# A change to a kernel

A Trainium2 kernel in raw Bass. Each change is traced through the code before it is run; then its result is given, and at the end why.

## The inputs

From the reference program:

~~~python
D_MODEL = 1024
BATCH = 1
SEQ = 512
DEPTH = 1
DEC_BATCH = 1
DEC_SEQ = 1024
PAST_LEN = 128
MIX_DIM = D_MODEL
POOL_WINDOWS = (2, 4, 8, 16)
N_POOL_GROUPS = len(POOL_WINDOWS)
POOL_DIM = MIX_DIM // 2
POOL_GROUP_DIM = POOL_DIM // N_POOL_GROUPS
N_HEADS = 8
QK_NOPE_DIM = 64
QK_ROPE_DIM = 32
V_HEAD_DIM = 64
ATTN_DIM = N_HEADS * V_HEAD_DIM
Q_LORA_RANK = 384
KV_LORA_RANK = 256
ROPE_THETA = 10000.0
Q_BLOCK = 128
IN_PROJ_DIM = POOL_DIM + Q_LORA_RANK + KV_LORA_RANK + QK_ROPE_DIM
N_EXPERTS = 16
CAPACITY_FACTOR = 2
FFN_HIDDEN = 512
LN_EPS = 1e-5
RMS_EPS = 1e-6
DEEPNORM_ALPHA = (2.0 * DEPTH) ** 0.25
DEEPNORM_BETA = (8.0 * DEPTH) ** -0.25
kernel_name = "hybrid_pool_mla_expert_choice_encoder"
_drawn_inputs = setup_inputs
def setup_inputs(seed: int = 0) -> dict:
    key = jax.random.key(seed)
    ks = jax.random.split(key, 24)
    f32 = jnp.float32
    L = DEPTH
    def nrm(k, shape, scale):
        return jax.random.normal(k, shape, f32) * scale
    return {
        "x_prompt": jax.random.normal(ks[0], (BATCH, SEQ, D_MODEL), f32),
        "x_sample": jax.random.normal(ks[1], (DEC_BATCH, DEC_SEQ, D_MODEL), f32),
        "ln_in_g": 1.0 + nrm(ks[2], (D_MODEL,), 0.02),
        "ln_in_b": nrm(ks[3], (D_MODEL,), 0.02),
        "w_in": nrm(ks[4], (L, D_MODEL, IN_PROJ_DIM), D_MODEL ** -0.5),
        "w_pool": nrm(ks[5], (L, N_POOL_GROUPS, POOL_GROUP_DIM, POOL_GROUP_DIM), POOL_GROUP_DIM ** -0.5),
        "pool_scale": 1.0 + nrm(ks[6], (L, POOL_DIM), 0.1),
        "q_norm_g": 1.0 + nrm(ks[7], (L, Q_LORA_RANK), 0.02),
        "w_uq": nrm(ks[8], (L, Q_LORA_RANK, N_HEADS * (QK_NOPE_DIM + QK_ROPE_DIM)), Q_LORA_RANK ** -0.5),
        "kv_norm_g": 1.0 + nrm(ks[9], (L, KV_LORA_RANK), 0.02),
        "w_ukv": nrm(ks[10], (L, KV_LORA_RANK, N_HEADS * (QK_NOPE_DIM + V_HEAD_DIM)), KV_LORA_RANK ** -0.5),
        "w_o": nrm(ks[11], (L, MIX_DIM, D_MODEL), MIX_DIM ** -0.5 * DEEPNORM_BETA),
        "ln1_g": 1.0 + nrm(ks[12], (L, D_MODEL), 0.02),
        "ln1_b": nrm(ks[13], (L, D_MODEL), 0.02),
        "w_router": nrm(ks[14], (L, D_MODEL, N_EXPERTS), D_MODEL ** -0.5),
        "w_gate": nrm(ks[15], (L, N_EXPERTS, D_MODEL, FFN_HIDDEN), D_MODEL ** -0.5),
        "w_up": nrm(ks[16], (L, N_EXPERTS, D_MODEL, FFN_HIDDEN), D_MODEL ** -0.5),
        "w_down": nrm(ks[17], (L, N_EXPERTS, FFN_HIDDEN, D_MODEL), FFN_HIDDEN ** -0.5 * DEEPNORM_BETA),
        "ln2_g": 1.0 + nrm(ks[18], (L, D_MODEL), 0.02),
        "ln2_b": nrm(ks[19], (L, D_MODEL), 0.02),
    }
def setup_inputs(seed=0):
    import zlib
    import numpy as np
    out = dict(_drawn_inputs(seed))
    spreads = {}
    factors = {'ln_in_b': 2.879,
     'q_norm_g': 8.0,
     'kv_norm_g': 8.0,
     'ln2_g': 24.351,
     'ln2_b': 23.88,
     'pool_scale': 4.472,
     'ln1_g': 2.677,
     'ln1_b': 3.73}
    for name, (base, spread) in spreads.items():
        noise = np.random.default_rng([zlib.crc32(name.encode()), seed]).standard_normal(out[name].shape)
        drawn = base * np.exp(spread * noise) if base else spread * noise
        out[name] = __import__('jax').numpy.asarray(drawn.astype(out[name].dtype))
    for name, factor in factors.items():
        out[name] = (out[name] * factor).astype(out[name].dtype)
    return out
~~~

## The kernel

This version passes the check below. Parts that the changes do not touch are left out, as marked.

~~~python
from contextlib import ExitStack
import concourse.bass as bass
from concourse import mybir
import numpy as np
F32, F32R, U32, I32 = mybir.dt.float32, mybir.dt.float32r, mybir.dt.uint32, mybir.dt.int32
ALU, ACT, AX = mybir.AluOpType, mybir.ActivationFunctionType, mybir.AxisListType
P = 128
D = 1024
S_SAMPLE, S_PROMPT = 1024, 512
T = S_SAMPLE + S_PROMPT
N_TILES = T // P
SAMPLE_TILES = S_SAMPLE // P
POOL_WINDOWS = (2, 4, 8, 16)
POOL_DIM, GROUP = 512, 128
N_HEADS, NOPE, ROPE, V_DIM = 8, 64, 32, 64
QK = NOPE + ROPE
Q_RANK, KV_RANK = 384, 256
IN_DIM = POOL_DIM + Q_RANK + KV_RANK + ROPE
N_EXPERTS, FFN = 16, 512
CAP_SAMPLE, CAP_PROMPT = 2 * S_SAMPLE // N_EXPERTS, 2 * S_PROMPT // N_EXPERTS
# ... lines 21 to 23 left out
KD = D // P
QT_, KVT_ = Q_RANK // P, KV_RANK // P
class Scope:
    def __init__(self, nc, ctx):
        self.nc, self.ctx, self.sems = nc, ctx, []
    def sb(self, name, shape, dt=F32):
        return self.ctx.enter_context(self.nc.sbuf_tensor(name, shape, dt))
    def ps(self, name, shape=(P, 512)):
        return self.ctx.enter_context(self.nc.psum_tensor(name, list(shape), F32))
    def sem(self, name):
        self.sems.append(self.ctx.enter_context(self.nc.semaphore(name)))
        return self.sems[-1]
    def clear_semaphores(self):
        with self.nc.Block() as block:
            @block.gpsimd
            def _(pool):
# ... lines 40 to 43 left out
    for n, after in zip(numbers, numbers[1:] + [None]):
# ... lines 45 to 47 left out
def three_passes(nc, out, a_hi, a_lo, b_hi, b_lo, first, last):
    nc.tensor.matmul(out, a_hi, b_hi, start=first, stop=False)
    nc.tensor.matmul(out, a_hi, b_lo, start=False, stop=False)
    return nc.tensor.matmul(out, a_lo, b_hi, start=False, stop=last)
def wait_carrier(nc, cell):
    nc.vector.memset(cell[:, :], 0.0)
def f32(ap):
    return ap.bitcast(F32)
def phase_project(nc, ident, dram):
    with ExitStack() as ctx:
        m = Scope(nc, ctx)
        x_in = m.sb("x_in", [P, 2, D])
        x0 = m.sb("x0", [P, 2, D])
# ... lines 61 to 68 stand in the diff
        rstd = m.sb("ln_rstd", [P, 2])
        half_neg = m.sb("minus_half", [P, 2])
        eps = m.sb("eps_ln_rms_rms", [P, 3])
        carrier = m.sb("wait_carrier", [P, 1])
# ... lines 73 to 78 left out
        q_g, kv_g = m.sb("q_norm_gain", [P, QT_]), m.sb("kv_norm_gain", [P, KVT_])
        qT, kvT = m.sb("qT", [P, QT_, 2 * P]), m.sb("kvT", [P, KVT_, 2 * P])
        kvT_hi, kvT_lo = m.sb("kvT_hi", [P, 2, KVT_, P], F32R), m.sb("kvT_lo", [P, 2, KVT_, P], F32R)
        krT = m.sb("krT", [P, 2 * P])
        uT = m.sb("uT", [P, 4, 2 * P])
        v_out = m.sb("v_out", [P, 2, 512])
        ps_tr = [m.ps(f"ps_transpose{b}") for b in range(2)]
        ps_lat = [m.ps(f"ps_lat{b}") for b in range(2)]
        ps_u = [m.ps(f"ps_u{b}") for b in range(2)]
# ... lines 88 to 94 stand in the diff
        x_centred, x_scaled, x0_done = m.sem("a_x_centred"), m.sem("a_x_scaled"), m.sem("a_x0_done")
        x0_stored = [m.sem(f"a_x0_stored{s}") for s in range(2)]
        tr_done, tr_hi_done, tr_lo_done = m.sem("a_tr_done"), m.sem("a_tr_hi_done"), m.sem("a_tr_lo_done")
        lat_done, sq_done, rms_eps, rms_done = m.sem("a_lat_done"), m.sem("a_sq_done"), m.sem("a_rms_eps"), m.sem("a_rms_done")
# ... lines 99 to 101 left out
        kr_copied, kv_hi_done, kv_lo_done = m.sem("a_kr_copied"), m.sem("a_kv_hi_done"), m.sem("a_kv_lo_done")
        v_done, v_copied = m.sem("a_v_done"), m.sem("a_v_copied")
        v_stored = [m.sem(f"a_v_stored{s}") for s in range(2)]
        q_stored, kv_stored, kr_stored = m.sem("a_q_stored"), m.sem("a_kv_stored"), m.sem("a_kr_stored")
# ... lines 106 to 112 stand in the diff
        @block.sync
# ... lines 114 to 140 stand in the diff
                return dram[name][t * P:(t + 1) * P, :]
            def step(i, rows_of_tile, last=False):
                for b in range(2):
                    j = 2 * i + b
                    if not (last and b == 1):
                        for s in range(2):
                            sp.wait_ge(x_centred, 2 * j + s + 1)
                            load_x(rows_of_tile(2 * j + 2 + s), s)
                    for s in range(2):
                        sp.wait_ge(x0_done, 2 * j + s + 1)
                        sp.dma_start(dram["x0"][bass.ds((2 * j + s) * P, P), :], x0[:, s, :]).then_inc(x0_stored[s], 16)
                    cols = bass.ds(j * 2 * P, 2 * P)
                    sp.wait_ge(u_copied, 2 * j + 2)
                    sp.dma_start(dram["uT"].rearrange("(g p) t -> p g t", p=P)[:, :, cols], uT[:, :, :]).then_inc(u_stored, 16)
                    sp.wait_ge(latT_scaled, 4 * j + 4)
                    sp.dma_start(dram["qT"].rearrange("(g p) t -> p g t", p=P)[:, :, cols], qT[:, :, :]).then_inc(q_stored, 16)
                    sp.dma_start(dram["kvT"].rearrange("(g p) t -> p g t", p=P)[:, :, cols], kvT[:, :, :]).then_inc(kv_stored, 16)
                    sp.wait_ge(kr_copied, 2 * j + 2)
                    sp.dma_start(dram["krT"][:, cols], krT[:, :]).then_inc(kr_stored, 16)
                    for s in range(2):
                        sp.wait_ge(v_copied, 2 * j + s + 1)
                        sp.dma_start(dram["v"][bass.ds((2 * j + s) * P, P), :], v_out[:, s, :]).then_inc(v_stored[s], 16)
            with sp.Fori(0, PAIRS - 2) as i:
                step(i, lambda t: dram["x_sample"][bass.ds(t * P, P), :])
            for i in range(PAIRS - 2, PAIRS):
                step(i, rows_known, last=i == PAIRS - 1)
# ... lines 167 to 172 left out
        def _(pool):
# ... lines 174 to 176 left out
            pool.memset(k_rope[:, :, :], 0.0).then_inc(filled, 1)
            def reciprocal_std(j, s):
                pool.wait_ge(stats_done, 2 * j + s + 1)
                pool.tensor_tensor(rstd[:, s:s + 1], moments[:, s, 1:2], eps[:, 0:1], ALU.add).then_inc(eps_added, 1)
# ... lines 181 to 187 stand in the diff
                pool.tensor_tensor(rms[:, s, :], mean_sq[:, s, :], eps[:, 1:3], ALU.add).then_inc(rms_eps, 1)
                pool.wait_ge(rms_eps, 2 * j + s + 1)
                pool.tensor_tensor(rms[:, s, :], rms[:, s, :], half_neg[:, :], ALU.pow).then_inc(rms_done, 1)
            pool.wait_ge(filled, 4)
# ... lines 192 to 199 stand in the diff
                    more = not (last and b == 1)
                    if more:
                        reciprocal_std(j + 1, 0)
                        reciprocal_std(j + 1, 1)
                    latent_rms(j, 0)
                    if more:
                        add_bias(j + 1, 0)
                        add_bias(j + 1, 1)
                    latent_rms(j, 1)
            with pool.Fori(0, PAIRS - 1) as i:
                step(i)
            step(PAIRS - 1, last=True)
        @block.scalar
        def _(act):
            def round_x0T(j, s, slot):
                for h in range(2):
# ... lines 216 to 227 stand in the diff
                act.wait_ge(lat_done, 2 * (2 * j + s) + 1)
                act.wait_ge(sq_done, 2 * (2 * j + s))
                act.activation(squares[:, :], ps_lat[0][:, 0:Q_RANK], ACT.Square, scale=Q_RANK ** -0.5,
                               accum_out=mean_sq[:, s, 0:1]).then_inc(sq_done, 1)
                act.wait_ge(lat_done, 2 * (2 * j + s) + 2)
                act.wait_ge(sq_done, 2 * (2 * j + s) + 1)
                act.activation(squares[:, 0:KV_RANK], ps_lat[1][:, 0:KV_RANK], ACT.Square, scale=KV_RANK ** -0.5,
                               accum_out=mean_sq[:, s, 1:2]).then_inc(sq_done, 1)
            def copy_u(j, h):
                act.wait_ge(u_done, 2 * j + h + 1)
                act.wait_ge(u_stored, 16 * j)
                act.activation(uT[:, 2 * h:2 * h + 2, :], ps_u[h][:, :].rearrange("p (g t) -> p g t", g=2),
                               ACT.Copy).then_inc(u_copied, 1)
            def copy_latT(j, s):
                act.wait_ge(latT_scaled, 2 * (2 * j + s) + 2)
                act.activation(kvT_hi[:, s, :, :], kvT[:, :, s * P:(s + 1) * P], ACT.Copy).then_inc(kv_hi_done, 1)
                act.wait_ge(kr_stored, 16 * j)
                act.activation(krT[:, s * P:(s + 1) * P], ps_qr[:, Q_RANK:Q_RANK + P], ACT.Copy).then_inc(kr_copied, 1)
            def copy_v(j, s):
                act.wait_ge(v_done, 2 * j + s + 1)
                act.wait_ge(v_stored[s], 16 * j)
                act.activation(v_out[:, s, :], ps_lat[s][:, :], ACT.Copy).then_inc(v_copied, 1)
            def step(i, last=False):
                for b in range(2):
                    j = 2 * i + b
                    for s in range(2):
                        square(j, s)
                        copy_u(j, s)
                        copy_latT(j, s)
                        if not (last and b == 1):
                            round_x0T(j + 1, s, 1 - b)
                    for s in range(2):
                        copy_v(j, s)
            with act.Fori(0, PAIRS - 1) as i:
                step(i)
            step(PAIRS - 1, last=True)
        @block.vector
        def _(dve):
            def statistics(j, s):
                dve.wait_ge(x_loaded[s], 16 * (j + 1))
                if not (isinstance(j, int) and j == 0):
                    dve.wait_ge(eps_added, 2 * j + s - 1)
                    dve.wait_ge(x_centred, 2 * j + s - 1)
                for h in range(2):
                    nc.vector.bn_stats(stats[:, s, h, :], x_in[:, s, h * 512:(h + 1) * 512]).then_inc(stats_part, 1)
                dve.wait_ge(stats_part, 2 * (2 * j + s) + 2)
                wait_carrier(nc, carrier)
                nc.vector.bn_aggr(moments[:, s, :], stats[:, s, :, :].rearrange("p h c -> p (h c)")).then_inc(stats_done, 1)
            def normalise(j, s):
                dve.wait_ge(rstd_done, 2 * j + s + 1)
                if not (isinstance(j, int) and j == 0):
                    dve.wait_ge(tr_done, 2 * (2 * j + s - 1))
                    dve.wait_ge(x0_stored[s], 16 * j)
                nc.vector.tensor_scalar(x0[:, s, :], x_in[:, s, :], moments[:, s, 0:1], rstd[:, s:s + 1],
                                        ALU.subtract, ALU.mult).then_inc(x_centred, 1)
                dve.wait_ge(x_centred, 2 * j + s + 1)
                nc.vector.tensor_tensor(x0[:, s, :], x0[:, s, :], ln_g[:, :], ALU.mult).then_inc(x_scaled, 1)
            def rest_x0T(j, s, slot):
                for h in range(2):
                    dve.wait_ge(tr_hi_done, 2 * (2 * j + s) + h + 1)
                    hi = x0T_hi[slot][:, 4 * h:4 * h + 4, s * P:(s + 1) * P]
                    nc.vector.tensor_tensor(x0T_lo[slot][:, 4 * h:4 * h + 4, s * P:(s + 1) * P],
                                            ps_tr[h][:, :].rearrange("p (k t) -> p k t", t=P), f32(hi),
                                            ALU.subtract).then_inc(tr_lo_done, 1)
            def scale_latents(j, s, position):
                dve.wait_ge(rms_done, 2 * j + s + 1)
                t = 2 * j + s
                nc.vector.tensor_scalar(lat[:, s, 0:Q_RANK], ps_lat[0][:, 0:Q_RANK], rms[:, s, 0:1], None,
                                        ALU.mult).then_inc(lat_scaled, 1)
                nc.vector.tensor_scalar(lat[:, s, Q_RANK:], ps_lat[1][:, 0:KV_RANK], rms[:, s, 1:2], None,
                                        ALU.mult).then_inc(lat_scaled, 1)
                raw = ps_lat[1][:, KV_RANK:KV_RANK + ROPE]
                cos = rope_cos[:, bass.ds(position, 1), :].rearrange("p a c -> p (a c)")
                sin = rope_sin[:, bass.ds(position, 1), :].rearrange("p a c -> p (a c)")
                nc.vector.tensor_tensor(kr_cos[:, s, :], raw, cos, ALU.mult).then_inc(kr_products, 1)
                nc.vector.tensor_tensor(kr_sin[:, s, :], raw, sin, ALU.mult).then_inc(kr_products, 1)
# ... lines 304 to 306 left out
                for h in range(2):
                    a = kr_cos[:, s:s + 1, h * half:(h + 1) * half].to_broadcast([P, 2, half])
                    b = kr_sin[:, s:s + 1, (1 - h) * half:(2 - h) * half].to_broadcast([P, 2, half])
                    nc.vector.tensor_tensor(both[:, :, h * half:(h + 1) * half], a, b, ALU.add).then_inc(lat_scaled, 1)
            def scale_latT(j, s):
# ... lines 312 to 315 left out
                nc.vector.tensor_tensor(qT[:, :, s * P:(s + 1) * P], ps_qr[:, 0:Q_RANK].rearrange("p (k t) -> p k t", t=P),
                                        q_g[:, :].unsqueeze(2).to_broadcast([P, QT_, P]), ALU.mult).then_inc(latT_scaled, 1)
                nc.vector.tensor_tensor(kvT[:, :, s * P:(s + 1) * P], ps_kv[:, 0:KV_RANK].rearrange("p (k t) -> p k t", t=P),
                                        kv_g[:, :].unsqueeze(2).to_broadcast([P, KVT_, P]), ALU.mult).then_inc(latT_scaled, 1)
# ... lines 320 to 341 stand in the diff
                    j = 2 * i + b
                    more = not (last and b == 1)
                    if more:
                        statistics(j + 1, 0)
                        statistics(j + 1, 1)
                        normalise(j + 1, 0)
                    scale_latents(j, 0, positions + 2 * b)
                    if more:
                        normalise(j + 1, 1)
                    for s in range(2):
                        if s:
                            scale_latents(j, 1, positions + 2 * b + 1)
                        scale_latT(j, s)
                        if more:
                            rest_x0T(j + 1, s, 1 - b)
            with dve.Fori(0, PAIRS - 1) as i:
                step(i, 4 * i)
            step(PAIRS - 1, 0, last=True)
        @block.tensor
        def _(pe):
            def transpose_x0(j, s):
                pe.wait_ge(x0_done, 2 * j + s + 1)
                for h in range(2):
                    t = 2 * j + s
                    if not (isinstance(t, int) and t == 0):
                        pe.wait_ge(tr_lo_done, 2 * t + h - 1)
                    for k in range(4):
                        last = nc.tensor.transpose(ps_tr[h][:, k * P:(k + 1) * P],
                                                   x0[:, s, (4 * h + k) * P:(4 * h + k + 1) * P], ident[:, :])
                    last.then_inc(tr_done, 1)
            def latents(j, s, slot):
                t = 2 * j + s
# ... lines 374 to 394 stand in the diff
                last.then_inc(u_done, 1)
            def transpose_latents(j, s):
                t = 2 * j + s
                pe.wait_ge(lat_scaled, 4 * t + 4)
                if not (isinstance(t, int) and t == 0):
# ... lines 400 to 403 left out
                nc.tensor.transpose(ps_qr[:, Q_RANK:Q_RANK + P], k_rope[:, s, :], ident[:, :])
                for k in range(KVT_):
                    last = nc.tensor.transpose(ps_kv[:, k * P:(k + 1) * P],
                                               lat[:, s, Q_RANK + k * P:Q_RANK + (k + 1) * P], ident[:, :])
# ... lines 408 to 414 stand in the diff
                                        wv_hi[:, k, :], wv_lo[:, k, :], k == 0, k == KVT_ - 1)
                last.then_inc(v_done, 1)
# ... lines 417 to 428 stand in the diff
                    latents(j, 1, b)
                    pool_inputs(j, 1, b)
                    transpose_latents(j, 1)
                    if more:
                        transpose_x0(j + 1, 1)
                    for s in range(2):
# ... lines 435 to 441 stand in the diff
    with ExitStack() as ctx:
        m = Scope(nc, ctx)
        BLK = 512
        PAIRS, BLOCKS, UNITS = N_HEADS // 2, 6, 12
# ... lines 446 to 448 left out
        first_step = [[b for b, _ in steps].index(b) for b in range(BLOCKS)]
# ... lines 450 to 454 left out
        SPLIT = (0, 1, 2, 6, 7, 8)
        def output_parts(n):
            return [(u, part) for u in range(UNITS) for part in range(2 if u in SPLIT else 1) if last_step[u] + 2 + part == n]
        def o_cols(unit):
            return slice(unit % 2 * 2 * P, (unit % 2 + 1) * 2 * P)
        def finished_at(n):
            return [u for u in range(UNITS) if last_step[u] + (4 if u in SPLIT else 3) == n]
        def tile_of(n):
            b, tiles = steps[n]
            return slice(b % 3 * 4 + tiles[0], b % 3 * 4 + tiles[-1] + 1)
        def half_place(n, h):
            k, x = (0, h) if is_prompt(n) else (4 * h, steps[n][1][0] % 2)
            return slice(None), slice(k, k + 4), slice(x * P, (x + 1) * P)
        qn_hi, qn_lo = m.sb("qn_hi", [P, QT_, T], F32R), m.sb("qn_lo", [P, QT_, T], F32R)
        kvn_hi, kvn_lo = m.sb("kvn_hi", [P, KVT_, T], F32R), m.sb("kvn_lo", [P, KVT_, T], F32R)
# ... lines 470 to 472 left out
        v_parts = m.sb("v_hi_lo", [P, N_TILES, 2, 2, V_DIM], F32R)
        v_raw = m.sb("v_raw", [P, N_TILES, 2, V_DIM])
# ... lines 475 to 481 left out
        wk_raw = m.sb("wk_raw", [P, KVT_, 2, NOPE])
        wk_hi, wk_lo = m.sb("wk_hi", [P, KVT_, P], F32R), m.sb("wk_lo", [P, KVT_, P], F32R)
        o_low = m.sb("o_low", [V_DIM, 2 * P])
# ... lines 485 to 495 left out
        RING = 6
        lat_loaded = [m.sem(f"b_lat_loaded{s}") for s in range(RING)]
# ... lines 498 to 500 left out
        wq_widened, w_hi_done, w_lo_done = m.sem("b_wq_widened"), m.sem("b_w_hi_done"), m.sem("b_w_lo_done")
# ... lines 502 to 513 left out
        PIECE = T // 2
        piece_raw = m.sb("piece_raw", [P, RING - 2, PIECE])
        pieces = [("kvT", kvn_hi, kvn_lo, k, c) for k in range(KVT_) for c in range(2)] \
# ... lines 517 to 522 left out
        def piece_views(n, part):
            _, hi, lo, k, c = pieces[n]
            buf = hi if part == "hi" else lo
            cols = slice(c * PIECE, (c + 1) * PIECE)
# ... lines 527 to 536 left out
        def _(sp):
# ... lines 538 to 540 left out
            def load_v(v_column):
                sp.dma_start(v_raw[:, :, :, :].rearrange("p t h v -> p t (h v)"), v_rows[:, :, bass.ds(v_column, 2 * V_DIM)]).then_inc(v_loaded, 16)
            def load_weights(q_column, head):
                sp.dma_start(wq_raw[:, :, :, :].rearrange("p t h c -> p t (h c)"),
                             w_q[:, :, bass.ds(q_column, 2 * QK)]).then_inc(wq_loaded, 16)
                for k in range(KVT_):
                    sp.dma_start(wk_raw[:, k, :, :], w_k[k][:, bass.ds(head, 2), 0:NOPE]).then_inc(wk_loaded, 16)
            load_weights(0, 0)
            for n, (name, _, _, k, c) in enumerate(pieces):
                if n >= RING:
                    sp.wait_ge(lat_lo_done, splits_before[n - RING + 1])
                cols = slice(c * PIECE, (c + 1) * PIECE)
                rows, n_rows = (slice(k * P, (k + 1) * P), P) if k is not None else (slice(0, 2 * ROPE), 2 * ROPE)
                sp.dma_start(raw_piece(n, n_rows), dram[name][rows, cols]).then_inc(lat_loaded[n % RING], 16)
# ... lines 555 to 557 left out
            def step(i, last=False):
                if not last:
                    at = [sp.snap((i + 1) * 2 * size) for size in (QK, 1, V_DIM)]
                    sp.wait_ge(v_lo_done, i + 1)
                    sp.wait_ge(w_lo_done, 2 * i + 2)
                    load_weights(*at[0:2])
                    load_v(at[2])
                for b in range(BLOCKS):
                    head, blk = b // 3, b % 3
                    first = POOL_DIM + (2 * i + head) * V_DIM
                    rows = bass.ds(first if last else sp.snap(first), V_DIM)
                    sp.wait_ge(o_added, UNITS * i + 2 * b + 2)
                    sp.dma_start(dram["mixT"][rows, blk * BLK:(blk + 1) * BLK], o_out[:, b % 2, :]).then_inc(
                        o_last_stored if b == BLOCKS - 1 else o_stored[b % 2], 16)
                    if blk:
                        sp.wait_ge(inv_done, STEPS * i + last_step[2 * b + 1] + 1)
                        of_head = dram["inv"][bass.ds(2 * i + head if last else sp.snap(2 * i + head), 1), :]
                        tiles = slice(0, SAMPLE_TILES) if blk == 1 else slice(SAMPLE_TILES, N_TILES)
                        with nc.allow_non_contiguous_dma("a float per row, twice a head"):
                            sp.dma_start(of_head.rearrange("h (t p) -> p (h t)", p=P)[:, tiles], inv_sum[:, head, tiles]).then_inc(
                                inv_stored[head] if blk == 1 else inv_prompt_stored[head], 16)
# ... lines 579 to 581 left out
            for s in range(2):
                sp.wait_ge(o_stored[s], 16 * (3 - s) * PAIRS)
                sp.wait_ge(inv_stored[s], 16 * PAIRS)
        @block.gpsimd
        def _(pool):
# ... lines 587 to 589 left out
            for start, n in ((0, S_SAMPLE), (S_SAMPLE, S_PROMPT)):
# ... lines 591 to 595 left out
                for g, window in enumerate(POOL_WINDOWS):
# ... lines 597 to 603 left out
                    src, dst, other = u_in, sum_a, sum_b
                    pool.tensor_tensor(dst[:, 1:width], u_in[:, 0:width - 1], u_in[:, 1:width], ALU.add).then_inc(window_step, 1)
                    steps += 1
                    reach, size = 1, 2
                    while size < window:
                        src, dst, other = dst, other, dst
                        half = size // 2
                        lo, hi = reach + half, width - (reach - 1) - half
                        pool.wait_ge(window_step, steps)
                        pool.tensor_tensor(dst[:, lo:hi], src[:, lo - half:hi - half], src[:, lo + half:hi + half], ALU.add).then_inc(window_step, 1)
                        steps += 1
                        reach, size = lo, 2 * size
                    body = slice(PAD, PAD + n)
                    pool.wait_ge(window_step, steps)
                    pool.tensor_tensor(dst[:, body], dst[:, body], inv_count[:, 0:n], ALU.mult).then_inc(window_step, 1)
                    pool.wait_ge(window_step, steps + 1)
                    pool.tensor_tensor(dst[:, body], dst[:, body], u_in[:, body], ALU.subtract).then_inc(window_step, 1)
                    steps += 2
                    pool.wait_ge(window_step, steps)
                    pool.dma_start(dram["dT"][g * GROUP:(g + 1) * GROUP, start:start + n], dst[:, body]).then_inc(d_stored, 16)
            pool.wait_ge(d_stored, 16 * loads)
        @block.scalar
        def _(act):
            def round_weights(i):
                act.wait_ge(wk_loaded, 32 * (i + 1))
                act.wait_ge(k_done, 3 * i)
                act.activation(wk_hi[:, :, :], wk_raw[:, :, :, :].rearrange("p t h c -> p t (h c)"), ACT.Copy).then_inc(w_hi_done, 1)
                act.wait_ge(wq_widened, 4 * (i + 1))
                act.wait_ge(q_done, BLOCKS * i)
                act.activation(wq_hi[:, :, :, :], wq_wide[:, :, :, :], ACT.Copy).then_inc(w_hi_done, 1)
            round_weights(0)
            def round_pieces(first, after):
                for n in range(first, after):
                    act.wait_ge(lat_loaded[n % RING], 16 * (n // RING + 1))
# ... lines 638 to 714 left out
        def _(dve):
# ... lines 716 to 753 left out
            def rest_probsT(i, n):
# ... lines 755 to 760 left out
                for h in range(2):
                    dve.wait_ge(t_hi_done, HALVES * i + 2 * n + h + 1)
                    at = half_place(n, h)
# ... lines 764 to 825 left out
        def _(pe):
            def key_block(i, blk):
                if blk == 0:
                    pe.wait_ge(w_lo_done, 2 * i + 2)
                for k in range(KVT_):
                    cols = slice(blk * BLK, (blk + 1) * BLK)
# ... lines 832 to 834 left out
            def query_block(i, b):
# ... lines 836 to 840 left out
                for k in range(QT_):
                    cols = slice(blk * BLK, (blk + 1) * BLK)
# ... lines 843 to 845 left out
            def scores(i, n):
# ... lines 847 to 851 left out
                for x in range(2):
                    t, key = (tiles[x], S_SAMPLE) if is_prompt(n) else (tiles[0], x * BLK)
                    rows, cols = slice(t * P, (t + 1) * P), slice(key, key + BLK)
# ... lines 855 to 884 left out
            def step(i, last=False):
                for n in range(STEPS):
                    ahead = next_block(i, n, last)
                    scores(i, n)
                    if n:
                        transpose_probs(i, n - 1)
                    else:
                        pe.wait_ge(lat_lo_done, splits_before[-1])
                    if ahead and n == first_step[steps[n][0]]:
                        query_block(*ahead)
                    for unit, part in output_parts(n):
                        outputs(i, unit, part)
                transpose_probs(i, STEPS - 1)
                if not last:
                    key_block(i + 1, 0)
                    key_block(i + 1, 1)
                outputs(i, UNITS - 2)
                if not last:
                    key_block(i + 1, 2)
                outputs(i, UNITS - 1)
# ... lines 905 to 912 left out
class ExpertWeights:
    CHUNK, HALF, N_CHUNKS = 2048, FFN // 2, 6
    EARLY = 4
    GATE, UP, DOWN = (0, 2), (1, 3), (4, 5)
    def __init__(self, m, dram):
        self.dram = dram
        self.raw = m.sb("w_raw", [P, self.N_CHUNKS, self.CHUNK])
        self.hi = [m.sb(f"w_hi{c}", [P, self.CHUNK], F32R) for c in range(self.EARLY)]
        self.lo = [m.sb(f"w_lo{c}", [P, self.CHUNK], F32R) for c in range(self.EARLY)]
        self.loaded = [m.sem(f"expert_loaded{c}") for c in range(self.N_CHUNKS)]
        self.hi_done, self.lo_done = m.sem("expert_hi_done"), m.sem("expert_lo_done")
    def load(self, sp, e, c):
        if c in self.DOWN:
            rows = slice((c - 4) * 2 * P, (c - 3) * 2 * P)
            src = self.dram["w_down"][bass.ds(e, 1), rows, :].rearrange("e (k p) d -> p (e k) d", p=P)
            dst = self.raw[:, c, :].rearrange("p (k d) -> p k d", d=D)
        else:
            w = self.dram["w_gate" if c in self.GATE else "w_up"]
            cols = slice(c // 2 * self.HALF, (c // 2 + 1) * self.HALF)
            src = w[bass.ds(e, 1), :, cols].rearrange("e (k p) f -> p (e k) f", p=P)
            dst = self.raw[:, c, :].rearrange("p (k f) -> p k f", f=self.HALF)
        sp.dma_start(dst, src).then_inc(self.loaded[c], 16)
def phase_mix(nc, ident, dram, route, experts, late, first_rows):
    with ExitStack() as ctx:
        m = Scope(nc, ctx)
        w_raw = experts.raw[:, :, :].rearrange("p c (h d) -> p (c h) d", d=D)
        w_hi = [experts.hi[k // 2][:, k % 2 * D:(k % 2 + 1) * D] for k in range(KD)]
        w_lo = [experts.lo[k // 2][:, k % 2 * D:(k % 2 + 1) * D] for k in range(KD)]
# ... lines 941 to 944 left out
        x0, x1, acc = m.sb("x0_again", [P, 2, D]), m.sb("x1", [P, 2, D]), m.sb("acc_out", [P, 2, D])
        ln_g, ln_b = m.sb("ln1_g_all", [P, D]), m.sb("ln1_b_all", [P, D])
        stats, moments, rstd = m.sb("ln1_stats", [P, 2, 2, 6]), m.sb("ln1_moments", [P, 2, 2]), m.sb("ln1_rstd", [P, 2])
# ... lines 948 to 954 left out
        HALF_SAMPLE, HALF_PROMPT = S_SAMPLE // 2, S_PROMPT // 2
# ... lines 956 to 958 left out
        value, index = m.sb("topk_value", [P, CAP_SAMPLE + CAP_PROMPT]), m.sb("topk_index", [P, CAP_SAMPLE + CAP_PROMPT], U32)
# ... lines 960 to 969 left out
        w_loaded = [m.sem(f"c_w_loaded{k}") for k in range(KD)]
        w_hi_done, w_lo_done = m.sem("c_w_hi_done"), m.sem("c_w_lo_done")
# ... lines 972 to 976 left out
        wo_done, summed, stats_part, stats_done = m.sem("c_wo_done"), m.sem("c_summed"), m.sem("c_stats_part"), m.sem("c_stats_done")
        eps_added, rstd_done, centred, scaled, x1_done = (m.sem("c_" + x) for x in ("eps_added", "rstd_done", "centred", "scaled", "x1_done"))
# ... lines 979 to 988 left out
        JOIN = sum(a + b for a, b in EARLY_TOPK.values())
# ... lines 990 to 1007 left out
        def _(sp):
            def load_d(s, slot):
                sp.dma_start(d[:, slot, :, :], dram["dT"].rearrange("(k p) t -> p k t", p=P)[:, :, bass.ds(s * P, P)]).then_inc(d_loaded[slot], 16)
            def load_mix(s, slot):
                cols = bass.ds(s * P, P)
# ... lines 1013 to 1064 left out
        def _(pool):
# ... lines 1066 to 1075 left out
            def step(s, slot=None):
                slot = s % 2 if slot is None else slot
                if not has(s, 0):
                    return
                pool.wait_ge(stats_done, s + 1)
                pool.tensor_tensor(rstd[:, slot:slot + 1], moments[:, slot, 1:2], eps[:, :], ALU.add).then_inc(eps_added, 1)
                pool.wait_ge(eps_added, s + 1)
                pool.tensor_tensor(rstd[:, slot:slot + 1], rstd[:, slot:slot + 1], half_neg[:, :], ALU.pow).then_inc(rstd_done, 1)
                if isinstance(s, int) and s == N_TILES - 1:
                    return
                pool.wait_ge(scaled, s + 1)
                pool.tensor_tensor(x1[:, slot, :], x1[:, slot, :], ln_b[:, :], ALU.add).then_inc(x1_done, 1)
# ... lines 1088 to 1098 left out
        def _(act):
# ... lines 1100 to 1143 left out
        def _(dve):
# ... lines 1145 to 1194 left out
            def step(s, slot=None):
# ... lines 1196 to 1237 left out
                if has(s, 2):
                    dve.wait_ge(aff_turned, s - 1)
                    rows = rows_of(s - 2)
                    if rows == quarter(0):
                        to = affT[rows, bass.ds((s - 2) * P, P)]
                    elif rows == quarter(1):
                        at = (s - 2) * P - HALF_SAMPLE
                        to = affT[rows, at:at + P]
                    else:
                        at = (s - 2 - SAMPLE_TILES) % 2 * P
                        to = left[(JOIN - 1) % 2][rows, at:at + P]
# ... lines 1249 to 1264 left out
            for x, source in enumerate((index, value)):
                for part in range(4):
# ... lines 1267 to 1270 left out
                    to = lists[rows, x, :]
                    if part >= 2:
                        got = got.unsqueeze(1).to_broadcast([N_EXPERTS, 2, CAP_PROMPT])
                        to = to.rearrange("p (a c) -> p a c", a=2)
# ... lines 1275 to 1282 left out
            first, second = (lambda x: by_list(x)[:, :, 0:N_EXPERTS]), (lambda x: by_list(x)[:, :, 32:32 + N_EXPERTS])
# ... lines 1284 to 1295 left out
        def _(pe):
# ... lines 1297 to 1301 left out
            def output_slices(s, slot, order):
                for n in order:
# ... lines 1304 to 1306 left out
                    for h in range(2):
                        cols = slice(h * 512, (h + 1) * 512)
# ... lines 1309 to 1369 left out
class OutputNorm:
# ... lines 1371 to 1374 left out
        self.nc, self.dram = nc, dram
        rows = experts.raw[:, :, :].rearrange("p c (h d) -> p (c h) d", d=D)
        self.a, self.y = [rows[:, b, :] for b in range(self.SLOTS)], [rows[:, self.SLOTS + b, :] for b in range(self.SLOTS)]
        self.ln_g, self.ln_b = m.sb("ln2_g_all", [P, D]), m.sb("ln2_b_all", [P, D])
        self.g_wide, self.b_wide, self.unused = g_wide, b_wide, unused
        self.stats, self.moments = m.sb("ln2_stats", [P, 2, 2, 6]), m.sb("ln2_moments", [P, N_TILES, 2])
        self.rstd, self.minus_mean = m.sb("ln2_rstd", [P, N_TILES]), m.sb("ln2_minus_mean", [P, N_TILES])
# ... lines 1382 to 1406 left out
    def store(self, sp, t):
        self.wait_y(sp, t)
        name, first = ("y_sample", 0) if t < SAMPLE_TILES else ("y_prompt", SAMPLE_TILES)
# ... lines 1410 to 1413 left out
    def deviations_and_sum(self, pool):
        def reciprocal_std(pair):
            at = slice(2 * pair, 2 * pair + 2)
# ... lines 1417 to 1421 left out
        def add_bias(t):
            if t in self.ENDS_ON_VECTOR:
                return
            pool.wait_ge(self.scaled, len([x for x in range(t + 1) if x not in self.ENDS_ON_VECTOR]))
            y = self.y[t % self.SLOTS]
            pool.tensor_tensor(y, y, self.ln_b[:, :], ALU.add).then_inc(self.y_by_pool, 1)
# ... lines 1428 to 1461 left out
    def statistics_and_product(self, dve):
        nc = self.nc
        on_vector = [t for t in range(N_TILES) if t not in self.SUMS_ON_SCALAR]
        def statistics(t):
            if t not in on_vector:
                return
            n = on_vector.index(t)
            self.wait_loaded(dve, t)
            if n > 1:
                dve.wait_ge(self.stats_by_vector, n - 1)
            for h in range(2):
                nc.vector.bn_stats(self.stats[:, n % 2, h, :], self.a[t % self.SLOTS][:, h * 512:(h + 1) * 512]).then_inc(self.stats_part, 1)
            dve.wait_ge(self.stats_part, 2 * n + 2)
            wait_carrier(nc, self.carrier)
            nc.vector.bn_aggr(self.moments[:, t, :], self.stats[:, n % 2, :, :].rearrange("p h c -> p (h c)")).then_inc(self.stats_by_vector, 1)
# ... lines 1477 to 1501 left out
def phase_experts(nc, ident, dram, route, experts, first_rows):
    with ExitStack() as ctx:
        m = Scope(nc, ctx)
        CS, CP = CAP_SAMPLE, CAP_PROMPT
        N = CS + CP
        FT = FFN // P
        CHUNK, HALF, N_CHUNKS = experts.CHUNK, experts.HALF, experts.N_CHUNKS
        GATE, UP, DOWN = experts.GATE, experts.UP, experts.DOWN
        raw, loaded = experts.raw, experts.loaded
        w_hi = experts.hi + [m.sb(f"w_hi{c}", [P, CHUNK], F32R) for c in range(experts.EARLY, N_CHUNKS)]
        w_lo = experts.lo + [m.sb(f"w_lo{c}", [P, CHUNK], F32R) for c in range(experts.EARLY, N_CHUNKS)]
# ... lines 1513 to 1613 left out
            def step(e):
                copy_lists(e, 5 * e + 2)
                gather_rows(e + 2, 5 * e + 3)
                scatter_rows(e, 5 * e + 5)
# ... lines 1618 to 1837 left out
def build(nc, phases="ABCD"):
    dram = {}
    for name, shape in INPUTS.items():
        dram[name] = nc.dram_tensor("in_" + name, shape, F32, kind="ExternalInput").ap()
    for name, a in constants().items():
        dram[name] = nc.dram_tensor("in_" + name, a.shape, F32, kind="ExternalInput").ap()
    for name, shape in SCRATCH.items():
        dram[name] = nc.dram_tensor("scratch_" + name, shape, F32).ap()
    dram["y_prompt"] = nc.dram_tensor("y_prompt", (S_PROMPT, D), F32, kind="ExternalOutput").ap()
    dram["y_sample"] = nc.dram_tensor("y_sample", (S_SAMPLE, D), F32, kind="ExternalOutput").ap()
# ... lines 1848 to 1881 left out
~~~

## The check

Each version is built for the chip and then run in the instruction-level simulator with its race detector on. The run must end, and the outputs must be finite and agree with the reference within bounds. A version can fail by a data race, a semaphore race, a deadlock, NaN or inf, wrong values, a read of memory that it has not written, or a refusal by the build. The simulator fills memory that was never written with NaN and refuses most reads of bytes that still belong to an earlier tile.

## Change 1, to the kernel above

~~~diff
--- before.py
+++ after.py
@@ -61,8 +61,8 @@
         ln_g, ln_b = m.sb("ln_in_g_all", [P, D]), m.sb("ln_in_b_all", [P, D])
         x0T_hi = [m.sb(f"x0T_hi{s}", [P, KD, 2 * P], F32R) for s in range(2)]
         x0T_lo = [m.sb(f"x0T_lo{s}", [P, KD, 2 * P], F32R) for s in range(2)]
-        RING = 5
-        w_raw = m.sb("w_in_raw", [P, RING, IN_DIM])
+        LAT, SPLITS = IN_DIM - POOL_DIM, 2 * KD + KVT_
+        w_raw = m.sb("w_in_raw", [P, KD * LAT])
         w_hi, w_lo = m.sb("w_in_hi", [P, KD, IN_DIM], F32R), m.sb("w_in_lo", [P, KD, IN_DIM], F32R)
         wv_hi, wv_lo = m.sb("w_v_hi", [P, KVT_, 512], F32R), m.sb("w_v_lo", [P, KVT_, 512], F32R)
         stats, moments = m.sb("ln_stats", [P, 2, 2, 6]), m.sb("ln_moments", [P, 2, 2])
@@ -88,7 +88,7 @@
         ps_qr, ps_kv = m.ps("ps_latT_q_rope"), m.ps("ps_latT_kv")
         x_loaded = [m.sem(f"a_x_loaded{s}") for s in range(2)]
         consts_loaded, ln_loaded = m.sem("a_consts_loaded"), m.sem("a_ln_loaded")
-        w_loaded = [m.sem(f"a_w_loaded{s}") for s in range(RING)]
+        w_loaded = [m.sem(f"a_w_loaded{s}") for s in range(KD)]
         w_hi_done, w_lo_done = m.sem("a_w_hi_done"), m.sem("a_w_lo_done")
         stats_part, stats_done = m.sem("a_stats_part"), m.sem("a_stats_done")
         eps_added, rstd_done = m.sem("a_eps_added"), m.sem("a_rstd_done")
@@ -106,7 +106,20 @@
         filled = m.sem("a_filled")
         N_BLOCKS = N_TILES // 2
         PAIRS = N_BLOCKS // 2
-        X0T_AFTER = (3, 6)
+        X0T_AFTER = (1, 5)
+        def part(c):
+            if c < KD:
+                at, cols, k = c * LAT, slice(POOL_DIM, IN_DIM), c
+            elif c < 2 * KD:
+                at, cols, k = (c - KD) * POOL_DIM, slice(0, POOL_DIM), c - KD
+            else:
+                at, cols, k = KD * POOL_DIM + (c - 2 * KD) * 512, slice(0, 512), c - 2 * KD
+            hi, lo = (w_hi, w_lo) if c < 2 * KD else (wv_hi, wv_lo)
+            size = cols.stop - cols.start
+            return w_raw[:, at:at + size], hi[:, k, cols], lo[:, k, cols], at, size
+        def freed_by(c):
+            _, _, _, at, size = part(c)
+            return (at + size - 1) // LAT + 1
         SPLIT = Q_RANK
         ctx.callback(m.clear_semaphores)
         block = ctx.enter_context(nc.Block())
@@ -114,27 +127,30 @@
         def _(sp):
             def load_x(rows, s):
                 sp.dma_start(x_in[:, s, :], rows).then_inc(x_loaded[s], 16)
-            for s in range(2):
-                load_x(dram["x_sample"][s * P:(s + 1) * P, :], s)
             w_ukv_v = dram["w_ukv"].rearrange("(t p) (h c) -> t p h c", p=P, c=NOPE + V_DIM)
             def load_w(c):
-                if c >= RING:
-                    sp.wait_ge(w_lo_done, c - RING + 1)
-                if c < KD:
-                    sp.dma_start(w_raw[:, c % RING, :], dram["w_in"][c * P:(c + 1) * P, :]).then_inc(w_loaded[c % RING], 16)
+                to = part(c)[0]
+                if c >= KD:
+                    sp.wait_ge(w_lo_done, freed_by(c))
+                if c < 2 * KD:
+                    k, cols = c % KD, slice(POOL_DIM, IN_DIM) if c < KD else slice(0, POOL_DIM)
+                    sp.dma_start(to, dram["w_in"][k * P:(k + 1) * P, cols]).then_inc(w_loaded[c % KD], 16)
                 else:
-                    dst = w_raw[:, c % RING, 0:512].rearrange("p (h v) -> p h v", v=V_DIM)
-                    sp.dma_start(dst, w_ukv_v[c - KD][:, :, NOPE:]).then_inc(w_loaded[c % RING], 16)
+                    sp.dma_start(to.rearrange("p (h v) -> p h v", v=V_DIM), w_ukv_v[c - 2 * KD][:, :, NOPE:]).then_inc(w_loaded[c % KD], 16)
+            load_x(dram["x_sample"][0:P, :], 0)
             for dst, name in ((ln_g, "ln_in_g"), (ln_b, "ln_in_b")):
                 sp.dma_start(dst[:, :], dram[name].partition_broadcast(P)).then_inc(ln_loaded, 16)
-            for c in range(RING):
+            load_x(dram["x_sample"][P:2 * P, :], 1)
+            for c in range(KD):
                 load_w(c)
             sp.dma_start(rope_cos[:, :, :], dram["rope_cos"]).then_inc(consts_loaded, 16)
             sp.dma_start(rope_sin[:, :, :], dram["rope_sin"]).then_inc(consts_loaded, 16)
+            for c in range(KD, 2 * KD):
+                load_w(c)
             with nc.allow_non_contiguous_dma("a gain per partition, once"):
                 sp.dma_start(q_g[:, :], dram["q_norm_g"].rearrange("(t p) -> p t", p=P)).then_inc(consts_loaded, 16)
                 sp.dma_start(kv_g[:, :], dram["kv_norm_g"].rearrange("(t p) -> p t", p=P)).then_inc(consts_loaded, 16)
-            for c in range(RING, KD + KVT_):
+            for c in range(2 * KD, SPLITS):
                 load_w(c)
             def rows_known(t):
                 name, t = ("x_sample", t) if t < SAMPLE_TILES else ("x_prompt", t - SAMPLE_TILES)
@@ -181,7 +197,7 @@
                 pool.wait_ge(eps_added, 2 * j + s + 1)
                 pool.tensor_tensor(rstd[:, s:s + 1], rstd[:, s:s + 1], half_neg[:, 0:1], ALU.pow).then_inc(rstd_done, 1)
             def add_bias(j, s):
-                pool.wait_ge(x_scaled, 2 * j + s + 1)
+                pool.wait_ge(x_scaled, 2 * j + s - 1)
                 pool.tensor_tensor(x0[:, s, :], x0[:, s, :], ln_b[:, :], ALU.add).then_inc(x0_done, 1)
             def latent_rms(j, s):
                 pool.wait_ge(sq_done, 2 * (2 * j + s + 1))
@@ -192,8 +208,6 @@
             for s in range(2):
                 reciprocal_std(0, s)
             pool.wait_ge(ln_loaded, 32)
-            for s in range(2):
-                add_bias(0, s)
             def step(i, last=False):
                 for b in range(2):
                     j = 2 * i + b
@@ -216,12 +230,10 @@
                     act.wait_ge(tr_done, 2 * (2 * j + s) + h + 1)
                     act.activation(x0T_hi[slot][:, 4 * h:4 * h + 4, s * P:(s + 1) * P],
                                    ps_tr[h][:, :].rearrange("p (k t) -> p k t", t=P), ACT.Copy).then_inc(tr_hi_done, 1)
-            for c in range(KD + KVT_):
-                act.wait_ge(w_loaded[c % RING], 16 * (c // RING + 1))
-                if c < KD:
-                    act.activation(w_hi[:, c, :], w_raw[:, c % RING, :], ACT.Copy).then_inc(w_hi_done, 1)
-                else:
-                    act.activation(wv_hi[:, c - KD, :], w_raw[:, c % RING, 0:512], ACT.Copy).then_inc(w_hi_done, 1)
+            for c in range(SPLITS):
+                raw, hi, _, _, _ = part(c)
+                act.wait_ge(w_loaded[c % KD], 16 * (c // KD + 1))
+                act.activation(hi, raw, ACT.Copy).then_inc(w_hi_done, 1)
                 if c in X0T_AFTER:
                     round_x0T(0, X0T_AFTER.index(c), 0)
             def square(j, s):
@@ -320,22 +332,30 @@
                 dve.wait_ge(kv_hi_done, t + 1)
                 nc.vector.tensor_tensor(kvT_lo[:, s, :, :], kvT[:, :, s * P:(s + 1) * P], f32(kvT_hi[:, s, :, :]),
                                         ALU.subtract).then_inc(kv_lo_done, 1)
-            for s in range(2):
-                statistics(0, s)
+            def normalise_first(s):
+                dve.wait_ge(stats_done, s + 1)
+                nc.vector.scalar_tensor_tensor(out=x0[:, s, :], in0=x_in[:, s, :], scalar=moments[:, s, 0:1], in1=ln_g[:, :],
+                                               op0=ALU.subtract, op1=ALU.mult).then_inc(x_centred, 1)
+                dve.wait_ge(rstd_done, s + 1)
+                dve.wait_ge(x_centred, s + 1)
+                nc.vector.scalar_tensor_tensor(out=x0[:, s, :], in0=x0[:, s, :], scalar=rstd[:, s:s + 1], in1=ln_b[:, :],
+                                               op0=ALU.mult, op1=ALU.add).then_inc(x0_done, 1)
+            def rest_w(c):
+                raw, hi, lo, _, _ = part(c)
+                dve.wait_ge(w_hi_done, c + 1)
+                nc.vector.tensor_tensor(lo, raw, f32(hi), ALU.subtract).then_inc(w_lo_done, 1)
+            statistics(0, 0)
             dve.wait_ge(filled, 4)
             dve.wait_ge(ln_loaded, 32)
-            for s in range(2):
-                normalise(0, s)
-            for c in range(KD + KVT_):
-                dve.wait_ge(w_hi_done, c + 1)
-                if c < KD:
-                    nc.vector.tensor_tensor(w_lo[:, c, :], w_raw[:, c % RING, :], f32(w_hi[:, c, :]),
-                                            ALU.subtract).then_inc(w_lo_done, 1)
-                else:
-                    nc.vector.tensor_tensor(wv_lo[:, c - KD, :], w_raw[:, c % RING, 0:512], f32(wv_hi[:, c - KD, :]),
-                                            ALU.subtract).then_inc(w_lo_done, 1)
-                if c in X0T_AFTER:
-                    rest_x0T(0, X0T_AFTER.index(c), 0)
+            normalise_first(0)
+            statistics(0, 1)
+            rest_w(0)
+            rest_x0T(0, 0, 0)
+            normalise_first(1)
+            for c in range(1, SPLITS):
+                rest_w(c)
+                if c == X0T_AFTER[1]:
+                    rest_x0T(0, 1, 0)
             dve.wait_ge(consts_loaded, 64)
             def step(i, positions, last=False):
                 for b in range(2):
@@ -374,21 +394,31 @@
                 pe.wait_ge(tr_lo_done, 4 * j + 2 * s + 2)
                 pe.wait_ge(lat_scaled, 4 * t)
                 pe.wait_ge(kr_products, 2 * t)
-                for h, (c0, c1) in enumerate(((POOL_DIM, POOL_DIM + SPLIT), (POOL_DIM + SPLIT, IN_DIM))):
+                halves = ((POOL_DIM, POOL_DIM + SPLIT), (POOL_DIM + SPLIT, IN_DIM))
+                if isinstance(t, int) and t == 0:
+                    for k in range(KD):
+                        pe.wait_ge(w_lo_done, k + 1)
+                        for h, (c0, c1) in enumerate(halves):
+                            last = three_passes(nc, ps_lat[h][:, 0:c1 - c0], x0T_hi[slot][:, k, 0:P], x0T_lo[slot][:, k, 0:P],
+                                                w_hi[:, k, c0:c1], w_lo[:, k, c0:c1], k == 0, k == KD - 1)
+                            if k == KD - 1:
+                                last.then_inc(lat_done, 1)
+                    return
+                for h, (c0, c1) in enumerate(halves):
                     if s == 0 and not (isinstance(j, int) and j == 0):
                         pe.wait_ge(v_copied, 2 * j - 1 + h)
                     for k in range(KD):
-                        if isinstance(t, int) and t == 0 and h == 0:
-                            pe.wait_ge(w_lo_done, k + 1)
                         a_hi, a_lo = (x[slot][:, k, s * P:(s + 1) * P] for x in (x0T_hi, x0T_lo))
                         last = three_passes(nc, ps_lat[h][:, 0:c1 - c0], a_hi, a_lo,
                                             w_hi[:, k, c0:c1], w_lo[:, k, c0:c1], k == 0, k == KD - 1)
                     last.then_inc(lat_done, 1)
-            def pool_inputs(j, h, slot):
+            def pool_inputs(j, h, slot, first=False):
                 pe.wait_ge(u_copied, 2 * j)
                 for g in range(2):
                     c0 = (2 * h + g) * P
                     for k in range(KD):
+                        if first and h == 0 and g == 0:
+                            pe.wait_ge(w_lo_done, KD + k + 1)
                         last = three_passes(nc, ps_u[h][:, g * 2 * P:(g + 1) * 2 * P],
                                             w_hi[:, k, c0:c0 + P], w_lo[:, k, c0:c0 + P],
                                             x0T_hi[slot][:, k, :], x0T_lo[slot][:, k, :], k == 0, k == KD - 1)
@@ -408,7 +438,7 @@
                 last.then_inc(latT_done, 1)
             def values(j, s):
                 if isinstance(j, int) or s == 0:
-                    pe.wait_ge(w_lo_done, KD + KVT_)
+                    pe.wait_ge(w_lo_done, SPLITS)
                 pe.wait_ge(kv_lo_done, 2 * j + s + 1)
                 for k in range(KVT_):
                     last = three_passes(nc, ps_lat[s][:, :], kvT_hi[:, s, k, :], kvT_lo[:, s, k, :],
@@ -417,12 +447,12 @@
             for s in range(2):
                 transpose_x0(0, s)
             latents(0, 0, 0)
-            def step(i, last=False):
+            def step(i, last=False, first=False):
                 for b in range(2):
                     j = 2 * i + b
                     more = not (last and b == 1)
                     pe.wait_ge(tr_lo_done, 4 * j + 4)
-                    pool_inputs(j, 0, b)
+                    pool_inputs(j, 0, b, first=first and b == 0)
                     transpose_latents(j, 0)
                     if more:
                         transpose_x0(j + 1, 0)
@@ -435,7 +465,8 @@
                         values(j, s)
                     if more:
                         latents(j + 1, 0, 1 - b)
-            with pe.Fori(0, PAIRS - 1) as i:
+            step(0, first=True)
+            for i in range(1, PAIRS - 1):
                 step(i)
             step(PAIRS - 1, last=True)
 def phase_attention(nc, ident, dram, late):
~~~

### Trace

1. The diff, hunk by hunk.
 - `w_raw` changes from five slots of 1184 to `[P, KD * LAT]`, with `SPLITS` added.
 - `w_loaded` becomes eight semaphores.
 - `X0T_AFTER` becomes `(1, 5)`; `part` and `freed_by` are new.
 - SP: new load order, with latent columns first, then pool columns, then the two V pieces.
 - Pool: `add_bias` waits on `x_scaled` two lower, and `add_bias(0, s)` is gone.
 - ACT: 18 roundings through `part(c)`.
 - DVE: `normalise_first` and `rest_w` are new, and the order of the prologue changes.
 - PE: `latents` for tile 0 goes k-outer, `pool_inputs` gains `first`, `values` waits for `SPLITS`, and the step loop is unrolled.

2. Sizes. IN_DIM = 512+384+256+32 = 1184, so LAT = 672 and SPLITS = 16+2 = 18. `w_raw` holds 5376 floats (21504 bytes) against 5920 (23680 bytes) before, so it shrinks. Pieces 0..7 lie at 672c, the last ending at 5376. Pieces 8..15 lie at 512(c-8), ending at 4096. Pieces 16 and 17 end at 4608 and 5120. All are in bounds. Sources `[128, 672]` and `[128, 512]` match `to`, and `hi[:, k, cols]` matches `raw`.

3. Is a raw piece overwritten while still read? `freed_by(c)` is (at+size-1)//672+1:
 - c=8: 511 gives 1. c=9: 1023 gives 2. c=10: 1535 gives 3. c=11: 2047 gives 4.
 - c=12: 2559 gives 4. c=13: 3071 gives 5. c=14: 3583 gives 6. c=15: 4095 gives 7.
 - c=16: 4607 gives 7. c=17: 5119 gives 8.

 `w_lo_done` counts DVE subtractions in piece order, and each waits `w_hi_done, c + 1`, so ACT's read is over too. Piece 12 covers 2048..2559, inside piece 3 (2016..2687), which count 4 frees. Pieces 8..17 do not overlap each other. The bytes are protected.

4. Are the semaphore counts protected as well? ACT runs `act.wait_ge(w_loaded[c % KD], 16 * (c // KD + 1))`. Piece 4 waits `w_loaded[4] >= 16`, and piece 12 increments the same semaphore. The load of 12 needs `w_loaded[4]`'s first use to be over, meaning that SP is ordered after ACT's wait for piece 4 or after the increments which that wait counts. SP waits only `w_lo_done >= 4`, which proves pieces 0..3. Nothing printed between the loads of 4 and 12 waits on more: the rope DMAs have no wait, and loads 8..11 wait for 1, 2, 3 and 4.

5. Can that be realised? DMA 4 can be in flight when `w_lo_done` reaches 4, since DVE needs only pieces 0..3 for it. SP then issues DMA 12 on `w_loaded[4]`. The Trainium skill, on DMA and why the semaphore goes up by 16, states that two in-flight DMAs sharing one semaphore can fill the count together before the first has landed, and that completion is not FIFO per issuing engine. So `w_loaded[4] >= 16` can be met by increments of both. ACT would then read piece 4 partly unloaded.

6. The other pairs. Pieces 8, 9, 10 and 11 need 0, 1, 2 and 3, and wait for counts 1, 2, 3 and 4: ordered. Piece 13 waits 5 but needs piece 5 consumed (6); 14 waits 6 and needs 7; 15 waits 7 and needs 8. Piece 16 shares `w_loaded[0]` with 8, waits 7 and needs 9; 17 waits 8 and needs 10. The pattern is open for 12 to 17. The old ring had load c wait `c - RING + 1`, which proved its slot's predecessor consumed, semaphore included.

7. Does the new prologue hang? DVE: statistics(0,0), then `normalise_first(0)` needs `rstd_done` 1, for which Pool needs `stats_done` 1. `x0_done` reaches 1 and PE transposes tile 0. ACT rounds pieces 0 and 1, then `round_x0T(0,0)`. DVE has done `rest_w(0)` and meets `tr_hi_done` 1 and 2. PE tile 1 waits `x0_done` 2 and `tr_lo_done` 1, which DVE supplies. After c=5 ACT and DVE meet for tile 1. Loads 0..7 need no wait, and load 8 needs count 1. No cycle.

8. Counts for `x0`. DVE's first two `x0_done` increments precede Pool's, since `add_bias(1, 0)` waits `x_scaled >= 1` and DVE's first `x_scaled` is for tile (1,0). For j=1, s=1 it waits 2. `x_centred` still rises once per tile, so the SP reload of `x_in` is guarded by the only further reader. The arithmetic ((x-mean)·g)·rstd+b equals the old form.

9. Is `rstd` overwritten early, now that Pool skips the bias of block 0? Pool's `reciprocal_std(1, 0)` waits `stats_done` 3. DVE reaches that only after `rest_x0T(0, 1, 0)`, whose `tr_hi_done` follows `tr_done`, which follows `x0_done` 2, the completion of both reads of `rstd`. Closed.

10. `scalar_tensor_tensor` takes two SBUF tensors and an SBUF `[P,1]` scalar, all from partition 0, so no quadrant differs. Its write of `x0` and reread are separated by `wait_ge(x_centred, s + 1)`.

11. PE. Tile 0 alternates `ps_lat[0]` and `ps_lat[1]`, separate banks with one group each, `start` at k=0. `w_lo_done, k + 1` covers latent piece k. In `pool_inputs`, h=0, g=0 waits up to 16, covering g=1 and h=1 too. `values` waits 18. With PAIRS = 3 the steps are 0, 1, 2, as before.

12. Weighing. Memory ordering, progress and arithmetic hold. The fault is `w_loaded[c % KD]` reused for pieces 12..17 under a wait derived from bytes rather than from the semaphore's previous user. The missing order is structural and does not depend on timing, so a detector that looks at ordering should name it, first around `w_loaded[4]`. Any data race through piece 4 would follow from it. The forecast is a semaphore race.

Verdict before the run: it fails with a semaphore race (chance of passing: 8 in 100).

### Result

The version failed with a semaphore race.

~~~text
SemaphoreRace: SP (I-95) increments semaphore 109:a_w_loaded4 from 16 to 32 and is not ordered after Activation (I-375)'s wait for it >= 16, which can be met by SP (I-80) (incremented it to 16) and also by this update: on hardware the wait may pass after either.
~~~

## Trying a fix

Steps 4 and 5 found it: `SP (I-80)` is the load of piece 4 and the update from 16 to 32 is piece 12's, behind `freed_by(12)` = 4. The wait must also prove piece `c - KD` consumed, which closes step 6's pieces 13 to 17 too.

~~~diff
--- before.py
+++ after.py
@@ -132,5 +132,5 @@
                 to = part(c)[0]
                 if c >= KD:
-                    sp.wait_ge(w_lo_done, freed_by(c))
+                    sp.wait_ge(w_lo_done, max(freed_by(c), c - KD + 1))
                 if c < 2 * KD:
                     k, cols = c % KD, slice(POOL_DIM, IN_DIM) if c < KD else slice(0, POOL_DIM)
~~~

Loads 8 to 17 now wait for counts 1 to 10. Count `c - KD + 1` follows the scalar engine's wait for piece `c - KD`, so the next increment is ordered, and no byte guard weakens. Loads 16 and 17 need counts 9 and 10, supplied by pieces loaded earlier, so no cycle appears. No semaphore or space is added. The remaining risk is a fault in the new prologue or unrolled steps that this message hid; the printed counts show none. Chance of passing: 88 in 100.

The patched version passed the check.

The run confirms that the check finds no further fault once loads 12 to 17 wait for counts 5 to 10; the patched version was not run on a chip. The patch cures the fault and keeps the change. For c from 8 to 17 the `max` always yields `c - KD + 1`, so `freed_by` no longer decides anything. Loads 12 to 15 each wait for one more subtraction than before the patch, loads 16 and 17 for two more.

## Why change 1 failed

An increment of a reused semaphore must be ordered after the earlier wait on it, or after the increments which that wait counts. The rule comes from the message and from the Trainium skill's DMA page, on two DMAs in flight that share a semaphore. Before the change, `c - RING + 1` gave that order: its subtraction follows ACT's rounding, hence ACT's passed wait.

By that page a chip could be harmed: ACT could round a partly loaded piece 4. Not run.

The trace in hindsight. The forecast was right. Step 4 decided it, by separating the semaphore's previous user from the overwritten bytes; step 5 gave the mechanism. Steps 3 and 6 recount correctly: `freed_by` gives 1, 2, 3, 4, 4, 5, 6, 7, 7, 8, while `c - KD + 1` gives 1 to 10. Step 12's guess that `w_loaded[4]` comes first is confirmed by the message. The patched version settles, for the checker, the doubts closed in steps 7 to 11 about deadlock, `x0`, `rstd` and the PE order, since it leaves the lines of those steps unchanged apart from the wait in `load_w`.

To carry over. When a change gives DMA pieces a buffer layout that no longer matches their semaphore ring, check for each reused semaphore that the next increment is ordered after the earlier wait on it or after the increments which that wait counts, separately from proving that the overwritten bytes are free.
